# A change to a kernel

A Trainium2 kernel in raw Bass. Each change is traced through the code before it is run; then its result is given, and at the end why.

## The inputs

From the reference program:

~~~python
D_MODEL = 2048
BATCH = 1
SEQ = 512
DEPTH = 1
DEC_BATCH = 8
DEC_SEQ = 8
PAST_LEN = 2048
PAGE_SIZE = 128
D_CONV = D_MODEL // 2
CONV_GROUPS = 8
CONV_W = 31
HEAD_DIM = 128
N_HEADS = (D_MODEL // 2) // HEAD_DIM
N_KV_HEADS = 2
D_ATTN = N_HEADS * HEAD_DIM
D_MIX = D_CONV + D_ATTN
KV_W = N_KV_HEADS * HEAD_DIM
N_IDX_HEADS = 16
IDX_DIM = 64
TOPK_MAX = 256
Q_BLOCK = 128
ROPE_THETA = 10000.0
D_FF = 5632
FFN_CONV_W = 3
EPS = 1e-6
IN_SIZES = [D_CONV, D_CONV, D_ATTN, KV_W, KV_W, N_IDX_HEADS * IDX_DIM, IDX_DIM, N_IDX_HEADS]
IN_SPLITS = [sum(IN_SIZES[:i + 1]) for i in range(len(IN_SIZES) - 1)]
N_IN = sum(IN_SIZES)
kernel_name = 'hymba_conformer_dsa_convffn_step'
_drawn_inputs = setup_inputs
def setup_inputs(seed: int = 0) -> dict:
    key = jax.random.key(seed)
    ks = jax.random.split(key, 32)
    f32 = jnp.float32
    nrm = lambda k, shp, s: jax.random.normal(k, shp, f32) * s
    n_pages = PAST_LEN // PAGE_SIZE
    n_used = DEC_BATCH * n_pages
    n_pool = n_used + max(1, n_used // 4)
    page_table = jax.random.permutation(ks[0], n_pool)[:n_used].reshape(DEC_BATCH, n_pages).astype(jnp.int32)
    D = D_MODEL
    return {
        'x_prompt': nrm(ks[1], (BATCH, SEQ, D), 1.0),
        'x_sample': nrm(ks[2], (DEC_BATCH, DEC_SEQ, D), 1.0),
        'cache_k': nrm(ks[3], (DEPTH, n_pool, PAGE_SIZE, N_KV_HEADS, HEAD_DIM), 1.0),
        'cache_v': nrm(ks[4], (DEPTH, n_pool, PAGE_SIZE, N_KV_HEADS, HEAD_DIM), 1.0),
        'cache_kidx': nrm(ks[5], (DEPTH, n_pool, PAGE_SIZE, IDX_DIM), 1.0),
        'state_conv': nrm(ks[6], (DEPTH, DEC_BATCH, CONV_W - 1, D_CONV), 0.5),
        'state_ffn': nrm(ks[7], (DEPTH, DEC_BATCH, FFN_CONV_W - 1, 2 * D_FF), 1.0),
        'page_table': page_table,
        'c_prompt': nrm(ks[8], (BATCH, D), 1.0),
        'c_sample': nrm(ks[9], (DEC_BATCH, D), 1.0),
        'norm1': 1.0 + nrm(ks[10], (DEPTH, D), 0.02),
        'w_ada': nrm(ks[11], (DEPTH, D, 6 * D), 0.5 * D ** -0.5),
        'b_ada': nrm(ks[12], (DEPTH, 6 * D), 0.02),
        'w_in': nrm(ks[13], (DEPTH, D, N_IN), D ** -0.5),
        'g_q': 1.0 + nrm(ks[14], (DEPTH, HEAD_DIM), 0.02),
        'g_k': 1.0 + nrm(ks[15], (DEPTH, HEAD_DIM), 0.02),
        'w_dw_a': nrm(ks[16], (DEPTH, CONV_W, D_CONV), CONV_W ** -0.5),
        'b_dw_a': nrm(ks[17], (DEPTH, D_CONV), 0.02),
        'gn_g': 1.0 + nrm(ks[18], (DEPTH, D_CONV), 0.02),
        'gn_b': nrm(ks[19], (DEPTH, D_CONV), 0.02),
        'g_o': 1.0 + nrm(ks[20], (DEPTH, HEAD_DIM), 0.02),
        'w_out': nrm(ks[21], (DEPTH, D_MIX, D), D_MIX ** -0.5),
        'norm2': 1.0 + nrm(ks[22], (DEPTH, D), 0.02),
        'w_up': nrm(ks[23], (DEPTH, D, 2 * D_FF), D ** -0.5),
        'w_dw_f': nrm(ks[24], (DEPTH, FFN_CONV_W, 2 * D_FF), FFN_CONV_W ** -0.5),
        'b_dw_f': nrm(ks[25], (DEPTH, 2 * D_FF), 0.02),
        'w_down': nrm(ks[26], (DEPTH, D_FF, D), D_FF ** -0.5),
    }
def setup_inputs(seed=0):
    import zlib
    import numpy as np
    out = dict(_drawn_inputs(seed))
    spreads = {}
    factors = {'g_q': 8.0,
     'g_k': 2.809,
     'b_dw_a': 8.0,
     'gn_g': 38.73,
     'gn_b': 37.044,
     'g_o': 27.162,
     'norm2': 7.809,
     'b_dw_f': 8.0}
    for name, (base, spread) in spreads.items():
        noise = np.random.default_rng([zlib.crc32(name.encode()), seed]).standard_normal(out[name].shape)
        drawn = base * np.exp(spread * noise) if base else spread * noise
        out[name] = __import__('jax').numpy.asarray(drawn.astype(out[name].dtype))
    for name, factor in factors.items():
        out[name] = (out[name] * factor).astype(out[name].dtype)
    return out
~~~

## The kernel

This version passes the check below. Parts that the changes do not touch are left out, as marked.

~~~python
import numpy as np
import concourse.bass as bass
from concourse import mybir
from contextlib import ExitStack
F32 = mybir.dt.float32
F32R = mybir.dt.float32r
BF16 = mybir.dt.bfloat16
I32 = mybir.dt.int32
ACT = mybir.ActivationFunctionType
ALU = mybir.AluOpType
AX = mybir.AxisListType
D, SEQ, DB, DS = 2048, 512, 8, 8
NS = DB * DS
T = SEQ + NS
# ... lines 15 to 20 left out
NIH, IDXD = 16, 64
DFF = 5632
FT = DFF // 128
CW = 31
NC = 9
EPS = 1e-6
C_ZA, C_ZG, C_Q, C_K, C_V, C_QI, C_KI = 0, 1024, 2048, 3072, 3328, 3584, 4608
NIN = 4688
NEW = PAST + DS
# ... lines 30 to 36 stand in the diff
U_ADA = 0
U_IDX = U_ADA + 8 * 8
U_MIX = U_IDX + 9 * 2
U_QKV = U_MIX + 8 * 12
U_ADB = U_QKV + 12 * 2
# ... lines 42 to 44 left out
def const_table():
    cols, parts, at = {}, [], 0
# ... lines 47 to 85 left out
    add("ident", np.eye(128, dtype=np.float32))
    rep = np.zeros((NS, DB, 8, 8), np.float32)
    for b in range(DB):
# ... lines 89 to 91 left out
    pos = np.concatenate([np.arange(SEQ), np.tile(PAST + np.arange(DS), DB)]).astype(np.float32)
# ... lines 93 to 98 left out
class Tally:
    def __init__(self, base, i=0, per=0):
        self.base, self.i, self.per = base, i, per
        self.whole = ADA1 if base < U_QKV else ADA1 + ADA2 if base < U_ADB else ADA1 + ADA2 + ADA3
        self.mix = U_MIX <= base < U_QKV
        self.ring = base + (2 if base >= U_QKV else 0)
    def slot(self, k, n):
        assert self.per % n == 0
        if self.mix:
            return k % 2 if k < 4 else 2 + k % 2
        return (self.ring + k) % n
    def turn(self, k, n):
        if self.mix:
            s = self.slot(k, n)
            before = (U_MIX + 3 - s) // 4
            return before + (2 * self.i + k // 2 if k < 4 else 4 * self.i + (k - 4) // 2)
        late = (-8 if (self.ring + k) % n < 2 else 7) if self.base >= U_QKV else 0
        return (self.ring + k) // n + self.i * (self.per // n) + late
    def index(self, k):
        assert not self.mix or k < 4
        return self.base - self.whole + k + self.i * (self.per - 8 if self.mix else self.per)
class Chain:
    def __init__(self, eng, sem):
        self.eng, self.sem, self.n, self.sym, self.held = eng, sem, 0, 0, 0
# ... lines 123 to 125 left out
    def __call__(self, ins):
        self.raise_(ins)
        self.eng.wait_ge(self.sem, self.n + self.sym)
# ... lines 129 to 131 left out
    def catch(self):
        self.eng.wait_ge(self.sem, self.held + self.sym)
    def enter(self, i, start, per):
        self.start_n, self.per = self.n, per
# ... lines 136 to 140 left out
def layer_program(nc, x_prompt, x_sample, cache_k, cache_v, cache_kidx, state_conv, state_ffn, page_table,
# ... lines 142 to 144 left out
    V, A, G = nc.vector, nc.scalar, nc.gpsimd
    mm, tr = nc.tensor.matmul, nc.tensor.transpose
    ctx = ExitStack()
    with ctx:
        def sb(name, shape, dt=F32):
            return ctx.enter_context(nc.sbuf_tensor(name, shape, dt))
        def at(offset, name, shape, dt=F32):
            with ExitStack() as inner:
                if offset:
                    inner.enter_context(nc.sbuf_tensor(f"below_{name}", [128, offset // 4], F32))
                return inner.enter_context(nc.sbuf_tensor(name, shape, dt))
        def sem(name):
            return ctx.enter_context(nc.semaphore(name))
        ident_t = sb("ident", [128, 128])
        ident = ident_t[:, :]
# ... lines 160 to 185 left out
        ptab = sb("ptab", [1, DB * PAGES], I32)
        Osb = tmp[:, :, :].rearrange("p a b -> p (a b)")[:, 0:1024]
        TB = T * 4
        XB = KT * TB
# ... lines 190 to 196 left out
        o_sc = o_tab + 2 * TB
        scP = at(o_sc, "scP", [128, 3, 512])
# ... lines 199 to 202 left out
        cN = at(5 * D * 4 + 4096, "cN", [NC, D])
        rep32 = at(5 * D * 4 + 4096 + D * 4, "rep32", [NS, 512])
        xT = at(o_w, "xT", [128, KT, T])
        qiT = at(o_w, "qiT", [128, 8, T])
        o = o_w + 8 * TB
# ... lines 208 to 214 stand in the diff
        qiD = at(o + 18944 + TB, "qiD", [128, DB, NIH, DS])
        convT = at(o_w, "convT", [128, 8, T])
        hist = at(o, "hist", [128, CW - 1 + SEQ])
        hs = at(o + 2176, "hs", [128, DB, CW - 1 + DS])
        sg = at(o + 3456, "sg", [128, T])
        yb = at(o + 3456 + TB, "yb", [128, 2, T])
        ye = at(o + 3456 + 3 * TB, "ye", [128, SEQ])
        o_st = o + 3456 + 3 * TB + 4 * SEQ
        stN = at(o_st, "stN", [120, 2, 128])
        cvs = at(o_st + 1024, "cvs", [NS, 2, 128])
        prod = at(o_st + 2048, "prod", [128, DB, DS, CW])
        yc = at(o_st + 2048 + 4 * NS * CW, "yc", [128, T])
        qT = at(o, "qT", [128, 8, T])
        kT = at(o + 8 * TB, "kT", [128, 2, T])
        vNat = at(o + 10 * TB, "vNat", [128, 5, 256])
        vv = at(o + 10 * TB + 5120, "vv", [128, 2, T])
# ... lines 231 to 240 left out
        qD = at(o_tab + PADK * 4 + 8192, "qD", [128, DB, NH, DS])
# ... lines 242 to 245 left out
        gL = at(o_c + (GT + 1) * TB, "gL", [128, GT + 1, T], F32R)
        o_f = o_x + KT * TB
        up = at(o_f, "up", [128, 2, 2 + SEQ])
        us = at(o_f + 4128, "us", [128, 2, DB, 2 + DS])
        sF = at(o_f + 4800, "sF", [128, FT * 2, 2 * DB])
        uS = at(o_f + 10432, "uS", [128, 2, 2 * GT, 2 * DB])
# ... lines 252 to 257 left out
        ps_all = ctx.enter_context(nc.psum_tensor("ps", [128, 8, 512], F32))
        def bank(n, rows=128, c0=0, c1=512):
            return ps_all[0:rows, n, c0:c1]
        def pair(n, rows=128):
            return ps_all[0:rows, n:n + 2, 0:TH]
# ... lines 263 to 291 left out
        s_kd = [sem(f"s_kd{n}") for n in range(KID)]
        s_qsw = sem("s_qsw")
        s_kw, s_kwv, s_kit, s_kie, s_kio = [sem(n) for n in ("s_kw", "s_kwv", "s_kit", "s_kie", "s_kio")]
        s_is, s_ir, s_ia = sem("s_is"), sem("s_ir"), sem("s_ia")
        s_dt, s_de, s_ds, s_dr, s_da = [sem(n) for n in ("s_dt", "s_de", "s_ds", "s_dr", "s_da")]
# ... lines 297 to 326 left out
        def by8(ap):
            return ap.rearrange("p (b t) -> p b t", t=DS)
        def w(eng, s, v):
            if not isinstance(v, int) or v > 0:
                eng.wait_ge(s, v)
        def rows(ap, tiles):
            return ap.rearrange("(k p) n -> p k n", k=tiles)
        def turns(eng, start, end, body, chain=None, per=0):
            body(start)
            if end - start > 1:
                with eng.Fori(start + 1, end) as i:
                    if chain:
                        chain.enter(i, start + 1, per)
                    body(i)
                if chain:
                    chain.leave(end - start - 1)
        def pages_of(eng, dst, cache, b, p0, n, s):
            for k in range(n):
# ... lines 345 to 353 stand in the diff
                sp.wait_ge(s_lo, n + 1)
            def multiplied(n):
                sp.wait_ge(s_au, n + 1)
            def weight(u, k, src, width):
                sp.dma_start(raw[:, u.slot(k, 4), :].rearrange("p (k n) -> p k n", n=width), src)\
                    .then_inc(s_raw[u.slot(k, 4)], 16)
            def chunk(u, k, mat, col, width=128, before=None):
                for h in range(2):
                    if before:
                        before(h)
                    else:
                        taken(u.index(k + h) - 4)
                    s = u.slot(k + h, 4)
                    sp.dma_start(raw[:, s, 0:8 * width].rearrange("p (k n) -> p k n", n=width),
                                 rows(mat[h * 1024:h * 1024 + 1024, bass.ds(col, width)], 8)).then_inc(s_raw[s], 16)
            def ada(u, k, nb, before):
                for m in range(8):
                    before(m)
                    weight(u, k + m, rows(w_ada[0, m * 256:m * 256 + 256, bass.ds(nb * 512, 512)], 2), 512)
            win, wout, wup, wdn = w_in[0], w_out[0], w_up[0], w_down[0]
            sp.dma_start(cN[0:1, :], c_prompt).then_inc(s_c, 16)
            sp.dma_start(cN[1:NC, :], c_sample).then_inc(s_c, 16)
            ada(Tally(U_ADA), 0, 4, lambda m: multiplied(m - 4) if m >= 4 else None)
            with sp.Fori(1, 4) as i:
                ada(Tally(U_ADA, i, 8), 0, i + 4, lambda m: multiplied(i * 8 + m - 4))
            with sp.Fori(4, 8) as i:
                ada(Tally(U_ADA, i, 8), 0, i - 4, lambda m: multiplied(i * 8 + m - 4))
            for c in range(2):
                chunk(Tally(U_IDX), 2 * c, win, C_QI + 128 * c, before=lambda h: multiplied(ADA1 - 4 + 2 * c + h))
            with sp.Fori(1, 4) as i:
                for c in range(2):
                    chunk(Tally(U_IDX, i, 4), 2 * c, win, i * 256 + (C_QI + 128 * c))
            chunk(Tally(U_IDX), 16, win, C_KI, 80)
            sp.wait_ge(s_pt, 16)
            sp.wait_ge(s_X, KT)
            for n in range(0, KID, 2):
# ... lines 390 to 398 left out
            for n in range(KID, 32, 2):
                kid_load(sp, n)
            def half(u, k, h, mat, col):
                s = u.slot(k, 4)
                sp.dma_start(raw[:, s, :].rearrange("p (k n) -> p k n", n=128),
                             rows(mat[h * 1024:h * 1024 + 1024, col:col + 128], 8)).then_inc(s_raw[s], 16)
            def ada_part(u, k, m, nb):
                weight(u, k, rows(w_ada[0, m * 256:m * 256 + 256, nb * 512:nb * 512 + 512], 2), 512)
            def mix_weight(n):
                i, q = n // 4, n % 4
                u = Tally(U_MIX, i, 12)
                taken(u.index(q) - 2)
                half(u, q, q % 2, win, i * 128 + (C_ZG, C_ZA)[q // 2])
            def mix_ada(n):
                i, q = n // 4, n % 4
                u = Tally(U_MIX, i, 12)
                for m in (2 * q, 2 * q + 1):
                    if n:
                        multiplied(ADA1 + 8 * i + m - 2)
                    else:
                        taken(u.index(0) - 4 + m)
                    ada_part(u, 4 + m, m, i + 8)
            w(sp, s_scD, 1)
            mix_weight(0)
            mix_weight(1)
            mix_ada(0)
# ... lines 425 to 430 stand in the diff
                    sp.dma_start(stN[:, :, :], state_conv[0].rearrange("b r c -> (b r) c")[:, i * 128:i * 128 + 128]
                                 .rearrange("(h p) c -> p h c", h=2)).then_inc(s_stn, 16)
                mix_ada(n)
            nat = [(nk_p, nk_s, 0), (nk_p, nk_s, 1), (nv_p, nv_s, 0), (nv_p, nv_s, 1)]
            def kv_out(n):
                dp, ds_, g = nat[n]
                sp.wait_ge(s_ve, n + 1)
                src_p = stage[:, :] if n < 2 else vNat[:, 0:4, g * 128:g * 128 + 128]
                src_s = kS[:, :] if n < 2 else vNat[0:NS, 4, g * 128:g * 128 + 128]
                if n < 2:
                    src_p = src_p.rearrange("p (n d) -> p n d", d=HD)
                sp.dma_start(dp[0, 0, :, g, :].rearrange("(n p) d -> p n d", p=128), src_p).then_inc(s_vo, 16)
# ... lines 443 to 451 stand in the diff
                    kv_out(c - 3)
            for n in range(2, 4):
                kv_out(n)
            def k_pages(n):
                w(sp, s_ktt, 2 * (n - 3))
                if n == 2:
                    sp.wait_ge(s_oe, 4)
                pages_of(sp, lambda k: k_slot(n)[:, k, :], cache_k, n // 4, n % 4 * 4, 4, s_kp[n % 4])
            for n in range(8):
                ada(Tally(U_ADB + 8 * n), 0, 16 + n, lambda m: taken(Tally(U_OUT).index(m) - 4) if n == 0 and m < 4
                    else multiplied(ADA1 + ADA2 + 8 * n + m - 4))
                if n == 0:
                    sp.wait_ge(s_used, Tally(U_OUT).index(0) + 2)
                if n in (1, 2):
                    k_pages(n - 1)
            for n in range(2, 4 * DB):
                k_pages(n)
            sp.wait_ge(s_doe, DB)
            for n in range(5):
                w(sp, s_x2t, 4 * (n - 1))
                src = x_prompt[0, n * 128:n * 128 + 128, :] if n < 4 else x_sample.rearrange("b t d -> (b t) d")
                sp.dma_start(xN2[0:128 if n < 4 else NS, n % 2, :], src).then_inc(s_x2[n % 2], 16)
            for c in range(2):
                chunk(Tally(U_OUT), 2 * c, wout, 128 * c, before=lambda h: multiplied(ADA1 + ADA2 + ADA3 - 4 + 2 * c + h))
            with sp.Fori(1, 8) as i:
                for c in range(2):
                    chunk(Tally(U_OUT, i, 4), 2 * c, wout, i * 256 + 128 * c)
            def up_units(u, k, g, j, rows_of=None):
                for v in range(2):
                    def before(h):
                        taken(u.index(k + 2 * v + h) - 4)
                        if rows_of is not None and h + v == 0:
                            rows_ready(rows_of)
                    chunk(u, k + 2 * v, wup, g * (GT * 128) + (v * DFF + j * 128), before=before)
            def down_unit(u, k, g, m):
                taken(u.index(k) - 4)
# ... lines 488 to 532 left out
        def _(pool):
            G.memset(ones[:, :], 1.0).then_inc(s_ready, 1)
            G.memset(csT[:, :, NC:], 0.0).then_inc(s_ready, 1)
            def lo(u, k, n, width=1024):
                for m in range(k, k + n):
                    pool.wait_ge(s_hi, u.index(m) + 1)
# ... lines 539 to 557 left out
            lo(Tally(U_QKV), 0, 4)
            conv_rows(7)
            with pool.Fori(1, 6) as i:
                lo(Tally(U_QKV, i, 4), 0, 4)
            pool.wait_ge(s_used, Tally(U_OUT).index(0) + 2)
            for b in range(DB):
                w(pool, s_dv, b - 1)
                pages_of(pool, lambda k: Vp[:, b % 2, k, :], cache_v, b, 0, PAGES, s_vp[b % 2])
# ... lines 566 to 572 left out
        def _(act):
            act.dma_start(cst[:, :], consts[:, 0:n_small]).then_inc(s_cst, 16)
            a = cols["ident"][0]
            act.dma_start(ident, consts[:, a:a + 128]).then_inc(s_cst, 16)
# ... lines 577 to 580 left out
            for r, src, n in vec:
                act.dma_start(vN[r:r + n, 0, :], src.rearrange("(r c) -> r c", c=128)).then_inc(s_vec, 16)
# ... lines 583 to 590 left out
            for n in range(5):
                src = x_prompt[0, n * 128:n * 128 + 128, :] if n < 4 else x_sample.rearrange("b t d -> (b t) d")
                act.dma_start(xN[0:128 if n < 4 else NS, n, :], src).then_inc(s_x[n], 16)
# ... lines 594 to 599 left out
            def hi(u, k, n=1, width=1024):
                for m in range(k, k + n):
                    act.wait_ge(s_raw[u.slot(m, 4)], (u.turn(m, 4) + 1) * 16)
                    act.wait_ge(s_used, u.index(m) + 1)
# ... lines 604 to 641 left out
                operand_hi(0, 4 * n + 2, 4 * n + 4)
            hi(Tally(U_IDX), 2, 2)
            with act.Fori(1, 4) as i:
                hi(Tally(U_IDX, i, 4), 0, 4)
            hi(Tally(U_IDX), 16, 2, 640)
# ... lines 647 to 660 stand in the diff
                A.activation(row, row, ACT.Silu, scale=vT[:, 0, bass.ds(i + GN_G, 1)], bias=vT[:, 0, bass.ds(i + GN_B, 1)])\
                    .then_inc(s_cv, 1)
            def squares(i):
                act.wait_ge(s_mu, i + 1)
                A.activation(sq[:, 0, 0:SEQ], bank(6), ACT.Square)
# ... lines 666 to 680 left out
            def state_in(i):
                act.wait_ge(s_stt, i + 1)
                w(act, s_ps, 3 * (i - 1) + 1)
                A.activation(hs[:, :, 0:CW - 1], bank(5, 128, 0, 240).rearrange("p (b r) -> p b r", b=DB), ACT.Copy).then_inc(s_ste, 1)
            def mix(i):
# ... lines 686 to 701 left out
                act.wait_ge(s_used, u.index(1) + 3)
# ... lines 703 to 706 left out
                else:
                    hi(Tally(U_QKV), 0)
# ... lines 709 to 718 left out
            u = Tally(U_QKV)
# ... lines 720 to 741 left out
            for u in range(34):
# ... lines 743 to 750 left out
                S = (u // 8 + 1) * 128
                act.wait_ge(s_mx, u + 1)
                w(act, s_pt_, u - 1)
                A.activation(Pm[:, u % 2, 0:S], bank(u % 2, 128, 0, S), ACT.Exp, bias=small[:, 0, u % 8:u % 8 + 1],
                             accum_out=small[:, 1 + 6 * (u // 8 % 2), u % 8:u % 8 + 1]).then_inc(s_ex, 1)
            for b in range(DB + 1):
                if b < DB:
                    l = 5 * (b % 2)
                    act.wait_ge(s_dm, b + 1)
                    A.activation(Pd[:, 0:PAST], ps_all[0:NS, 4:8, :], ACT.Exp, bias=small[0:NS, 4, 0:1],
# ... lines 761 to 767 left out
            act.wait_ge(s_doe, DB)
            for k in range(KT):
                src = convT[:, k, :] if k < 8 else qT[:, k - 8, :]
                A.activation(XH[:, k, :], src, ACT.Copy).then_inc(s_mh, 1)
# ... lines 772 to 780 left out
            for half in range(2):
                act.wait_ge(s_snt, half + 1)
                if half == 0:
                    A.activation(sF[:, :, :].rearrange("p (h i) r -> p i h r", i=SN_T)[:, 0:8],
                                 ps_all[:, 4:6, :].rearrange("p a (i h r) -> p (a i) h r", h=8, r=16), ACT.Copy).then_inc(s_sne, 1)
# ... lines 786 to 794 left out
            def up_evac(u, k, g, j, v):
                e = 8 * g + 2 * j + v
                ch = g * GT + (j + v * FT)
                act.wait_ge(s_used, u.index(k) + 3)
# ... lines 799 to 810 left out
                A.activation(by8(tmp[:, v, SEQ:T]), us[:, v, :, 0:DS], ACT.Identity, bias=bias, scale=tap).then_inc(s_t0, 1)
# ... lines 812 to 885 left out
        def _(pe):
            pe.sem_inc(s_used, 2)
            def unit(u, m, dst, k0, first, last, width=128, kts=8, k_from=0, nn=0, stride=None, opH=None, opL=None, inc=True,
# ... lines 889 to 891 left out
                for k in range(k_from, kts):
# ... lines 893 to 896 left out
                    for wt, x in ((h, opH), (h, opL), (l, opH)):
                        for t in range(2):
                            st = first and k == 0 and wt is h and x is opH
                            sp_ = last and k == kts - 1 and wt is l
                            ins = mm(dst[:, t, :], wt, x(k0 + k, t), start=st, stop=sp_)
# ... lines 902 to 906 left out
            def gemm(u, k, slot, rows_=128, operand_from=None, quarter=None, middle=None, last_quarter=None):
                for m in range(2):
                    pe.wait_ge(s_lo, u.index(k + m) + 1)
# ... lines 910 to 923 left out
            def ada_unit(u, k, m, bk=4):
                s = u.slot(k + m, 4)
                pe.wait_ge(s_raw[s], (u.turn(k + m, 4) + 1) * 16)
                for kt in (2 * m, 2 * m + 1):
                    g = 32 * (kt % 4)
                    ins = mm(ps_all[g:g + 32, bk, :], csT[:, kt, :], raw[:, s, kt % 2 * 512:kt % 2 * 512 + 512],
                             start=kt < 4, stop=kt >= KT - 4)
                ins.then_inc(s_au, 1)
            def ada_sum(nth, bk=5):
                pe.wait_ge(s_adr, nth + 1)
                w(pe, s_ade, nth)
                for j in range(4):
                    ins = mm(bank(bk, 128, j * NC, j * NC + NC), adr[:, j * 128:j * 128 + 128], cc("fold"),
# ... lines 937 to 940 left out
            for k in range(KT):
                ins = tr(bank(6, 128, k * NC, k * NC + NC), cN[:, k * 128:k * 128 + 128], ident[0:NC, 0:NC])
# ... lines 943 to 945 left out
            for n, r in enumerate(vrows):
                if n == 4:
                    pe.wait_ge(s_cTe, 1)
                ins = tr(bank(7 if n < 4 else 6, 128, n % 4 * 128, n % 4 * 128 + r), vN[0:r, n, :], ident[0:r, 0:r])
# ... lines 950 to 953 left out
            for n in range(20):
# ... lines 955 to 960 left out
                for j in range(4):
                    c = (4 * q + j) * 128
                    ins = tr(bank(n % 4, 128, j * 128, j * 128 + r), xN[0:r, tt, c:c + 128], ident[0:r, 0:r])
                ins.then_inc(s_xt, 1)
            def sums(between):
                for k in range(KT):
# ... lines 967 to 969 left out
                    for t in range(2):
                        ins = mm(bank(6 + t, 128, 0, TH), ones[:, :], sq[:, k % 2, t * TH:t * TH + TH],
# ... lines 972 to 978 left out
            def rot64(c):
                pe.wait_ge(s_tmp, c + 1)
                w(pe, s_rope, c)
                for t in range(2):
                    ins = mm(bank(6 + t, 128, 0, TH), cc("rot64"), tmp[:, c % 2, t * TH:t * TH + TH], start=True, stop=True)
# ... lines 984 to 987 left out
            with pe.Fori(1, 4) as i:
                for c in range(2):
# ... lines 990 to 993 left out
                    for t in range(2):
                        ins = mm(bank(6 + t, 128, 0, TH), cc("rot64"), tmp[:, 1 - c, t * TH:t * TH + TH],
# ... lines 996 to 1001 left out
            for n in range(4):
                mm(bank(2, 128, n * 16, n * 16 + 16), tmp[0:80, 0, n * 128:n * 128 + 128], cc("selw", 80), start=True, stop=True)
            ins = mm(bank(2, 128, 64, 128), cc("expw", 80), tmp[0:80, 0, SEQ:T], start=True, stop=True)
            ins.then_inc(s_kw, 1)
            pe.wait_ge(s_rope, 8)
            for p in (0, 64):
                ins = mm(ps_all[p:p + 64, 1, :], ident[:, 64 - p:128 - p], qiT[:, :, SEQ:T], start=True, stop=True)
            ins.then_inc(s_qsw, 1)
            for t in range(2):
                mm(bank(4 + t, 128, 0, TH), cc("dup", 80), tmp[0:80, 0, t * TH:t * TH + TH], start=True, stop=True)
            for t in range(2):
                ins = mm(bank(6 + t, 128, 0, TH), cc("duprot", 80), tmp[0:80, 0, t * TH:t * TH + TH], start=True, stop=True)
            ins.then_inc(s_rot, 1)
            pe.wait_ge(s_rope, 9)
            for n in range(5):
                r = 128 if n < 4 else NS
                ins = tr(bank(3, r, n * 64, n * 64 + 64), kiT[0:64, n * 128:n * 128 + r], ident[0:64, 0:64])
            ins.then_inc(s_kit, 1)
# ... lines 1020 to 1062 stand in the diff
                w(pe, s_yn, i)
                mm(bank(6), cen[:, :], yb[:, i % 2, 0:SEQ], start=True, stop=True)
                mm(bank(7, 128, 0, NS), cen[:, :], yb[:, i % 2, SEQ:T], start=True, stop=True).then_inc(s_mu, 1)
            def column_sums(slot, done, bk):
                for n in range(5):
                    r = 128 if n < 4 else NS
                    ins = mm(bank(bk, r, 400 + n, 401 + n), sq[:, slot, n * 128:n * 128 + r], ones[:, 0:1], start=True, stop=True)
                ins.then_inc(done, 1)
            def spread(slot, bk):
                for n in range(5):
                    r = 128 if n < 4 else NS
                    ins = mm(bank(bk + n // 4, 128, n % 4 * 128, n % 4 * 128 + r), rs[0:r, slot, n:n + 1].to_broadcast([r, 128]),
                             ident[0:r, 0:r], start=True, stop=True)
# ... lines 1076 to 1082 left out
            def part(u, k, slot, m):
                pe.wait_ge(s_lo, u.index(k) + 1)
                unit(u, k, pair(2 * slot), m * 8, m == 0, m == 1, opH=XHt, opL=XLt)
            def last_rows(i):
                pe.wait_ge(s_ade, i + 9)
                pe.wait_ge(s_a, i + 1)
                mm(bank(5, NS, 64, 192), yS[:, :], ident, start=True, stop=True)
                tr(bank(5, 30, 192, 320), hist[:, SEQ:], ident).then_inc(s_at, 1)
            def state_in(i):
                pe.wait_ge(s_stn, 16 * (i + 1))
                w(pe, s_ae, i)
                for h in range(2):
                    ins = tr(bank(5, 128, h * 120, h * 120 + 120), stN[:, h, :], ident[0:120, 0:120])
# ... lines 1096 to 1127 left out
            def rot(m):
                pe.wait_ge(s_tmp, 10 + (m if m < 2 else m + 2))
                for t in range(2):
                    ins = mm(bank(6 + t, 128, 0, TH), rotG[:, 1 if m < 2 else 0, :], tmp[:, m % 2, t * TH:t * TH + TH],
# ... lines 1132 to 1140 left out
            def natural(src):
                for n in range(4):
                    tr(bank(6, 128, n * 128, n * 128 + 128), src[:, n * 128:n * 128 + 128], ident)
                tr(bank(7, NS, 0, 128), src[:, SEQ:T], ident).then_inc(s_vt, 1)
            u = Tally(U_QKV)
# ... lines 1146 to 1186 left out
            def logits(u):
                blk, h = u // 8, u % 8
                S = (blk + 1) * 128
# ... lines 1190 to 1192 left out
                out = bank(u % 2, 128, 0, S)
                if blk:
                    mm(out, identB[:, :], biasP[:, blk - 1, 0:S], start=True, stop=False)
                else:
                    mm(out, identB[:, :], triB[:, :], start=True, stop=False)
                mm(out, qT[:, h, blk * 128:blk * 128 + 128], kT[:, h // 4, 0:S], start=False, stop=True).then_inc(s_lg, 1)
# ... lines 1199 to 1244 left out
            def d_logits(b):
                pe.wait_ge(s_kte, 8 * b + 8)
                for ch in range(5):
                    S = 512 if ch < 4 else NS
# ... lines 1249 to 1282 left out
            for b in range(DB):
# ... lines 1284 to 1290 left out
                tr(bank(0, 128, 256, 320), Osb[0:NS, 0:128], ident[0:64, 0:64]).then_inc(s_dot, 1)
# ... lines 1292 to 1326 left out
            def state_rows(g, par):
# ... lines 1328 to 1330 left out
                tr(bank(5, 4 * GT, 128, 256), uP[:, par, :, :].rearrange("p q r -> p (q r)"), ident).then_inc(s_fot, 1)
# ... lines 1332 to 1335 left out
            def down(u, k, g, par, m, kts=GT, k_from=0):
                gh = lambda kk, t: gH[:, slot_of(par, kk), t * TH:t * TH + TH]
                gl = lambda kk, t: gL[:, slot_of(par, kk), t * TH:t * TH + TH]
                pe.wait_ge(s_lo, u.index(k) + 1)
# ... lines 1340 to 1368 left out
            def y_tr(n):
                pe.wait_ge(s_dy, 16 * 10 + n + 3)
                w(pe, s_ye, n - 1)
                for t in range(4):
                    tr(bank(n % 2, 128, t * 128, t * 128 + 128), x1T[:, n, t * 128:t * 128 + 128], ident)
                tr(bank(4 + n % 2, NS, 0, 128), x1T[:, n, SEQ:T], ident).then_inc(s_yt, 1)
# ... lines 1375 to 1389 left out
        def _(dve):
            link = Chain(dve, s_dve)
            TT, TS, STT = V.tensor_tensor, V.tensor_scalar, V.scalar_tensor_tensor
# ... lines 1393 to 1397 left out
            V.tensor_copy(identB[:, :], ident)
            TS(cen[:, :], ident, -1.0 / 128, None, ALU.add)
            V.tensor_copy(repB[:, :], rep32[:, :])
            TS(triB[:, :], cc("tri"), -1.0, BLOCKED, ALU.is_lt, ALU.mult)
# ... lines 1402 to 1411 left out
            TS(rotG[:, 0, :], cc("rot128"), v0(G_Q), None, ALU.mult)
            TS(rotG[:, 1, :], cc("rot128"), v0(G_K), None, ALU.mult)
            def x_in(n, bk, s_in, s_out, to=xT):
# ... lines 1415 to 1417 left out
                V.tensor_copy(to[:, 4 * q:4 * q + 4, tt * 128:tt * 128 + r],
# ... lines 1419 to 1421 left out
            def modulation(norm, sc):
                link(STT(modA[:, :, :], adaT[:, sc:sc + KT, :], 1.0, norm().unsqueeze(2).to_broadcast([128, KT, NC]),
                         ALU.add, ALU.mult))
            def operand(n0, sh, scaled):
                at0 = n0 * 2 * KT
                for k in range(KT + 1):
                    if scaled and k % 4 == 0 and k < KT:
                        dve.wait_ge(s_ade, 5 + k // 4)
                    if k < KT:
                        t = tmp[:, k % 2, :]
                        src = xT[:, k, :] if scaled else x1T[:, k, :]
                        if not scaled:
                            link(TT(t, src, rstd[:, :], ALU.mult))
                            src = t
                        TS(t[:, 0:SEQ], src[:, 0:SEQ], modA[:, k, 0:1], adaT[:, sh + k, 0:1], ALU.mult, ALU.add)
                        link(TT(by8(t[:, SEQ:T]), by8(src[:, SEQ:T]), modA[:, k, 1:].unsqueeze(2).to_broadcast([128, DB, DS]),
                                ALU.mult))
                        TT(by8(t[:, SEQ:T]), by8(t[:, SEQ:T]), adaT[:, sh + k, 1:].unsqueeze(2).to_broadcast([128, DB, DS]),
# ... lines 1440 to 1459 left out
            def evac(unit_done, slot, rows_=128, to=tmp):
                dve.wait_ge(s_used, unit_done + 3)
                V.tensor_copy(halves(to[0:rows_, slot, :]), pair(2 * slot, rows_)).then_inc(s_tmp, 1)
            dve.wait_ge(s_tab, 16)
            evac(Tally(U_IDX).index(1), 0)
            evac(Tally(U_IDX).index(3), 1)
            with dve.Fori(1, 4) as i:
                link.enter(i, 1, 2)
                for c in range(2):
                    rope64(c, 2 * i + (c - 1), qiT[:, bass.ds(2 * i + (c - 2), 1), :].rearrange("p a t -> p (a t)"))
                    dve.wait_ge(s_rope, 2 * i + (c - 1))
                    evac(Tally(U_IDX, i, 4).index(2 * c + 1), c)
                link.leave(3)
            rope64(0, 7, qiT[:, 6, :])
            dve.wait_ge(s_rope, 7)
            evac(Tally(U_IDX).index(17), 0, 80)
            rope64(1, 8, qiT[:, 7, :])
            dve.wait_ge(s_rope, 8)
            for_sample = lambda q: q[:, :, SEQ:T].rearrange("p c (b t) -> p b c t", t=DS)
            dve.wait_ge(s_qsw, 1)
            by_head = qiD[:, :, :, :].rearrange("p b (c o) t -> p b c o t", o=2)
            for p, o_ in ((0, 0), (64, 1)):
                for b in range(DB):
                    own, sw = qiT[p:p + 64, :, SEQ + 8 * b:SEQ + 8 * b + 8], bank(1).rearrange("p (c n) -> p c n", c=8)
# ... lines 1484 to 1488 left out
            link(V.memset(W8[:, :, :], 0.0))
            for b in range(DB):
                last = TT(W8[:, b, b * 8:b * 8 + 8], m1[:, b * 8:b * 8 + 8], cc("tmask"), ALU.mult)
# ... lines 1492 to 1495 left out
            TT(kiT[:, :], sq[:, 0, :], rstd[:, :], ALU.add).then_inc(s_rope, 1)
            dve.wait_ge(s_kit, 1)
            V.tensor_copy(stage[:, 0:256], bank(3, 128, 0, 256))
            V.tensor_copy(kS[:, 0:64], bank(3, NS, 256, 320)).then_inc(s_kie, 1)
            for n in range(48):
                j, h = n // 16, n % 16
                S = (j + 2) * 128
# ... lines 1503 to 1521 stand in the diff
            TT(scD[:, PAST:NEW], bank(5, NS, 0, DS), cc("tri8", NS), ALU.add).then_inc(s_scD, 1)
            dve.wait_ge(s_scD, 1)
            def bearer():
                V.memset(dum[:, :], 0.0)
            def take_prompt():
                bearer()
                for j in range(3):
                    last = V.max(out=mx8[:, j, :], in_=scP[:, j, 0:(j + 2) * 128])
                link(last)
                bearer()
                for j in range(3):
                    s = scP[:, j, 0:(j + 2) * 128]
                    last = V.match_replace(out=s, in_to_replace=mx8[:, j, :], in_values=s, imm_value=TAKEN)
                link(last)
            def take_sample():
                bearer()
                link(V.max(out=mx8[0:NS, 3, :], in_=scD[:, :]))
                bearer()
                link(V.match_replace(out=scD[:, :], in_to_replace=mx8[0:NS, 3, :], in_values=scD[:, :], imm_value=TAKEN))
# ... lines 1541 to 1548 left out
            def windows():
                a = hs[:, :, :]
                return bass.AP(a.tensor, a.offset, [list(a.ap[0]), list(a.ap[1]), [1, DS], [1, CW]])
            def mix(i):
                u = Tally(U_MIX, i, 12)
                dve.wait_ge(s_used, u.index(3) + 3)
# ... lines 1555 to 1564 left out
                taps = taps.unsqueeze(1).unsqueeze(1).to_broadcast([128, DB, DS, CW])
                TS(even, hist[:, 0:SEQ], w_tap(i, 0), bias, ALU.mult, ALU.add).then_inc(s_pe_, 1)
                TS(odd, hist[:, 1:1 + SEQ], w_tap(i, 1), None, ALU.mult).then_inc(s_po, 1)
                for k in range(2, CW):
# ... lines 1569 to 1575 left out
                    if k == 8:
                        dve.wait_ge(s_ps, 3 * i + 2)
                        TS(own, own, bias, None, ALU.add).then_inc(s_ps, 1)
                    if k == 14 and i:
                        inverse(0, s_vsq, i)
                    if k == 22 and i == 7:
                        evac(Tally(U_QKV).index(1), 0)
                    if k == 26 and i:
                        norm_group(i - 1)
                    if k % 2 == 0:
                        dve.wait_ge(s_pe_, 16 * i + k // 2)
                        STT(even, hist[:, k:k + SEQ], w_tap(i, k), even, ALU.mult, ALU.add).then_inc(s_pe_, 1)
                    else:
                        dve.wait_ge(s_po, 15 * i + k // 2)
                        STT(odd, hist[:, k:k + SEQ], w_tap(i, k), odd, ALU.mult, ALU.add).then_inc(s_po, 1)
                dve.wait_ge(s_pe_, 16 * i + 16)
                dve.wait_ge(s_po, 15 * i + 15)
# ... lines 1593 to 1598 stand in the diff
                mix(i)
            def rope(m):
                slot = m % 2
                dve.wait_ge(s_rot, m + 10)
                dve.wait_ge(s_qq, m + 1)
                link.hold(STT(tmp[:, slot, :], tmp[:, slot, :], v0(G_K if m < 2 else G_Q), COS, ALU.mult, ALU.mult))
# ... lines 1605 to 1617 left out
            u = Tally(U_QKV)
            evac(u.index(3), 1)
            for n in range(3):
                take_prompt()
            take_sample()
            evac(u.index(5), 0, to=vv)
# ... lines 1624 to 1627 left out
            take_sample()
            for c in range(3, 13):
                if c < 7:
                    take_prompt()
                elif c < 12:
                    take_sample()
# ... lines 1634 to 1644 left out
                if c < 12:
                    take_sample()
                rope(c - 3)
                head(c - 3)
                if c < 12:
                    evac(u.index(2 * c + 1), c % 2, to=vv if c == 3 else tmp)
            dve.wait_ge(s_used, Tally(U_OUT).index(0) + 2)
            for j in range(3):
                S = (j + 2) * 128
                last = TS(biasP[:, j, 0:S], scP[:, j, 0:S], TAKEN_LIM, BLOCKED, ALU.is_ge, ALU.mult)
# ... lines 1655 to 1659 left out
            def o_norm(blk):
# ... lines 1661 to 1665 left out
                o = ps_all[:, b0:b0 + 2, :].rearrange("p a (h d) -> p (a h) d", h=4)
# ... lines 1667 to 1673 left out
            def o_out(blk):
                b0 = 4
                dve.wait_ge(s_ot, blk + 1)
                o = ps_all[:, b0:b0 + 2, :].rearrange("p a (h d) -> p (a h) d", h=4)
                TS(qT[:, :, blk * 128:blk * 128 + 128], o, go, None, ALU.mult).then_inc(s_oe, 1)
# ... lines 1679 to 1683 left out
            for s in range(32 + 4):
# ... lines 1685 to 1688 left out
                if 0 <= s - 1 < 32:
                    u = s - 1
                    S = (u // 8 + 1) * 128
                    dve.wait_ge(s_pt_, u + 1)
                    w(dve, s_pv, u - 1)
                    V.tensor_copy(PTs[:, u % 2, 0:S], bank(2 + u % 2, 128, 0, S)).then_inc(s_pe, 1)
                if s >= 9 and (s - 9) % 8 == 0:
# ... lines 1696 to 1702 stand in the diff
            TT(by8(biasD[:, PAST:PADK]), by8(cc("own", NS)), b8[:, :].unsqueeze(1).to_broadcast([NS, 8, 8]), ALU.add)
            V.tensor_copy(qD[:, :, :, :], for_sample(qT)).then_inc(s_bias, 1)
            def key_out(b):
                for q in range(4):
                    for g in range(2):
# ... lines 1708 to 1712 left out
            def d_max(b):
                dve.wait_ge(s_dl, b + 1)
                V.tensor_reduce(out=sm(4, 1), in_=ps_all[0:NS, 4:8, :], axis=AX.XY, op=ALU.max, negate=True)
# ... lines 1716 to 1720 left out
            for b in range(DB):
# ... lines 1722 to 1729 left out
                if b + 1 < DB:
# ... lines 1731 to 1735 left out
                link(TS(Osb[0:NS, 0:128], bank(0, NS, 128, 256), sm(5, 2), None, ALU.mult))
# ... lines 1737 to 1740 left out
                TS(Osb[0:NS, 0:128], Osb[0:NS, 0:128], sm(5, 4), None, ALU.mult).then_inc(s_dn, 1)
                if b + 2 < DB:
                    key_out(b + 2)
                dve.wait_ge(s_dot, b + 1)
                TS(qT[:, :, SEQ + 8 * b:SEQ + 8 * b + 8], bank(0, 128, 256, 320).rearrange("p (h t) -> p h t", t=DS),
                   go, None, ALU.mult).then_inc(s_doe, 1)
            for k in range(KT):
                src = convT[:, k, :] if k < 8 else qT[:, k - 8, :]
                dve.wait_ge(s_mh, k + 1)
                TT(XL[:, k, :], src, XH[:, k, :].bitcast(F32), ALU.subtract).then_inc(s_X, 1)
# ... lines 1751 to 1754 left out
            def residual(n, slot, gate, done, s_out):
                a, b_ = bank(2 * slot, 128, 0, TH), bank(2 * slot + 1, 128, 0, SEQ - TH)
                gp = adaT[:, bass.ds(n + gate, 1), 0:1].rearrange("p a c -> p (a c)")
                gs = adaT[:, bass.ds(n + gate, 1), 1:NC].rearrange("p a c -> p (a c)").unsqueeze(2).to_broadcast([128, DB, DS])
                row = x1T[:, bass.ds(n, 1), :].rearrange("p a t -> p (a t)")
                link.hold(TT(by8(yS[:, :]), by8(bank(2 * slot + 1, 128, SEQ - TH, TH)), gs, ALU.mult))
                STT(row[:, 0:TH], a, gp, row[:, 0:TH], ALU.mult, ALU.add)
                STT(row[:, TH:SEQ], b_, gp, row[:, TH:SEQ], ALU.mult, ALU.add)
# ... lines 1763 to 1765 left out
            with dve.Fori(0, 8) as i:
                link.enter(i, 0, 2)
                for c in range(2):
                    dve.wait_ge(s_used, Tally(U_OUT, i, 4).index(2 * c + 1) + 3)
# ... lines 1770 to 1778 left out
            def conv3(g, j, v, par):
                e = 8 * g + 2 * j + v
                ch = g * GT + (j + v * FT)
                tap = lambda k: vT[:, 5 + k, bass.ds(ch, 1)]
# ... lines 1783 to 1786 left out
                link.hold(STT(pa, up[:, v, 1:1 + SEQ], tap(1), pa, ALU.mult, ALU.add))
                link(STT(sa, us[:, v, :, 1:1 + DS], tap(1), sa, ALU.mult, ALU.add))
                V.tensor_copy(uS[:, par, v * GT + j, :].rearrange("p (b r) -> p b r", r=2), us[:, v, :, DS:])
                V.tensor_copy(uP[:, par, v * GT + j, :], up[:, v, SEQ:])
                STT(pa, up[:, v, 2:2 + SEQ], tap(2), pa, ALU.mult, ALU.add)
                STT(sa, us[:, v, :, 2:2 + DS], tap(2), sa, ALU.mult, ALU.add).then_inc(s_c3, 1)
# ... lines 1793 to 1805 left out
            def down_out(u, k, g, n):
                if n % 2 == 0:
                    dve.wait_ge(s_dq, 8 * g + (n // 2 + 1))
                else:
                    dve.wait_ge(s_used, u.index(k + n // 2) + 3)
# ... lines 1811 to 1863 left out
~~~

## The check

Each version is built for the chip and then run in the instruction-level simulator with its race detector on. The run must end, and the outputs must be finite and agree with the reference within bounds. A version can fail by a data race, a semaphore race, a deadlock, NaN or inf, wrong values, a read of memory that it has not written, or a refusal by the build. The simulator fills memory that was never written with NaN and refuses most reads of bytes that still belong to an earlier tile.

## Change 1, to the kernel above

~~~diff
--- before.py
+++ after.py
@@ -30,7 +30,6 @@
 PADK = PAST + NS
 K_PROMPT, K_DEC = 128, 256
 OUTSIDE, TAKEN, TAKEN_LIM, BLOCKED = -1e38, -3e38, -2e38, -1e30
-SCORE_BANKS = (4, 6, 7)
 KID = 8
 NG, GT = 11, 4
 SN_T = 11
@@ -208,7 +207,7 @@
         kid = at(o, "kid", [128, KID, 4, IDXD])
         kiT = at(o + 8192, "kiT", [128, T])
         kTb = at(o + 8192 + TB, "kTb", [128, 4, 256])
-        rel = at(o + 12288 + TB, "rel", [128, 2, 512])
+        rel = at(o + 25344, "rel", [128, 4, 512])
         W8 = at(o + 16384 + TB, "W8", [128, DB, NS])
         wN = at(o + 18432 + TB, "wN", [128, 4, 16])
         m1 = at(o + 18688 + TB, "m1", [128, NS])
@@ -345,9 +344,12 @@
                 pg = eng.value_load(ptab[0:1, b * PAGES + p0 + k:b * PAGES + p0 + k + 1], min_val=0, max_val=POOL - 1)
                 eng.dma_start(dst(k), cache[0, bass.ds(pg, 1)].rearrange(
                     "a s g d -> s (a g d)" if len(cache.shape) == 5 else "a s d -> s (a d)")).then_inc(s, 16)
+        def part_of(t):
+            return (t // 8 + t % 2 * 4, t % 8 // 2) if t < 32 else ((t - 32) // 2 + t % 2 * 4, 5)
         def kid_load(eng, n):
             w(eng, s_dt, n - KID + 1)
-            pages_of(eng, lambda k: kid[:, n % KID, (0, 2, 1, 3)[k], :], cache_kidx, n // 4, n % 4 * 4, 4, s_kd[n % KID])
+            b, ch = part_of(n)
+            pages_of(eng, lambda k: kid[:, n % KID, (0, 2, 1, 3)[k], :], cache_kidx, b, ch * 4, 4, s_kd[n % KID])
         @block.sync
         def _(sp):
             def taken(n):
@@ -425,6 +427,9 @@
             for n in range(1, 32):
                 if n < 31:
                     mix_weight(n + 1)
+                else:
+                    taken(Tally(U_QKV).index(0) - 2)
+                    half(Tally(U_QKV), 0, 0, win, C_K)
                 if n % 4 == 1:
                     i = n // 4
                     w(sp, s_stt, i)
@@ -443,9 +448,11 @@
                 sp.dma_start(ds_[0, :, :, g, :].rearrange("b t d -> (b t) d"), src_s).then_inc(s_vo, 16)
             u = Tally(U_QKV)
             n = ADA1 + ADA2
-            before = [lambda: taken(u.index(0) - 2), lambda: taken(u.index(0) - 1), lambda: multiplied(n - 2), lambda: multiplied(n - 1)]
-            for c in range(4):
-                chunk(u, 2 * c, win, C_K + 128 * c, before=(lambda h: before[2 * c + h]()) if c < 2 else None)
+            taken(u.index(0) - 1)
+            half(u, 1, 1, win, C_K)
+            chunk(u, 2, win, C_K + 128, before=lambda h: multiplied(n - 2 + h))
+            for c in range(2, 4):
+                chunk(u, 2 * c, win, C_K + 128 * c)
             for c in range(8):
                 chunk(u, 2 * c + 8, win, C_Q + 128 * c)
                 if c in (3, 4):
@@ -647,14 +654,17 @@
             for n in range(48):
                 S = (n // 16 + 2) * 128
                 act.wait_ge(s_is, n + 1)
-                w(act, s_ia, n - 1)
-                A.activation(rel[:, n % 2, 0:S], bank(6 + n % 2, 128, 0, S), ACT.Relu).then_inc(s_ir, 1)
+                w(act, s_ia, n - 3)
+                A.activation(rel[:, n % 4, 0:S], bank(4 + n % 4, 128, 0, S), ACT.Relu).then_inc(s_ir, 1)
             act.wait_ge(s_ia, 48)
-            for x in range(72):
-                t, a, n = (x // 2, x % 2 * 256, 256) if x < 64 else (x - 32, 0, DS)
-                act.wait_ge(s_ds, x + 1)
-                w(act, s_da, t - 1)
-                A.activation(rel[:, t % 2, a:a + n], bank(SCORE_BANKS[x % 3], 128, 0, n), ACT.Relu).then_inc(s_dr, 1)
+            for p in range(20):
+                act.wait_ge(s_ds, 2 * p + 2 if p < 16 else p + 17)
+                w(act, s_da, 2 * p - 2)
+                to, src = rel[:, 2 * p % 4:2 * p % 4 + 2, :], ps_all[:, 6:8, :].rearrange("p j (a c) -> p a j c", a=2)
+                if p < 16:
+                    A.activation(to.rearrange("p a (j c) -> p a j c", j=2), src, ACT.Relu).then_inc(s_dr, 1)
+                else:
+                    A.activation(to[:, :, 0:DS], src[:, :, 0, 0:DS], ACT.Relu).then_inc(s_dr, 1)
             def silu_conv(i):
                 act.wait_ge(s_yn, i + 1)
                 row = convT[:, bass.ds(i, 1), :].rearrange("p a t -> p (a t)")
@@ -1020,43 +1030,50 @@
             for n in range(48):
                 j, h = n // 16, n % 16
                 S, p = (j + 2) * 128, h % 2 * 64
-                w(pe, s_ir, n - 1)
-                mm(bank(6 + n % 2, 128, 0, S), qiT[p:p + 64, h // 2, (j + 1) * 128:(j + 2) * 128], kiT[p:p + 64, 0:S],
+                if n % 2 == 0:
+                    w(pe, s_ir, n - 2)
+                mm(bank(4 + n % 4, 128, 0, S), qiT[p:p + 64, h // 2, (j + 1) * 128:(j + 2) * 128], kiT[p:p + 64, 0:S],
                    start=True, stop=True).then_inc(s_is, 1)
             pe.wait_ge(s_kie, 1)
             pe.wait_ge(s_kwv, 1)
             pe.wait_ge(s_ir, 48)
-            def k_tr(t):
-                pe.wait_ge(s_kd[t % KID], 64 * (t // KID + 1))
-                w(pe, s_de, t)
-                for k in range(2):
-                    ins = tr(bank(5, 128, k * 128, k * 128 + 128),
-                             kid[:, t % KID, 2 * k:2 * k + 2, :].rearrange("p a d -> p (a d)"), ident)
-                ins.then_inc(s_dt, 1)
-            def d_score(t):
-                for j in range(2 if t < 32 else 1):
-                    x = 2 * t + j if t < 32 else 32 + t
-                    w(pe, s_dr, x - 2)
-                    b, p = (t // 4 if t < 32 else t - 32), 64 * j
-                    if j == 0 and t < 32:
-                        pe.wait_ge(s_de, t + 1)
-                    keys = kTb[p:p + 64, t % 4, :] if t < 32 else kiT[0:64, SEQ + 8 * b:SEQ + 8 * b + 8]
-                    mm(bank(SCORE_BANKS[x % 3], 128, 0, 256 if t < 32 else DS), qiD[p:p + 64, b, :, :].rearrange("p c t -> p (c t)"),
-                       keys, start=True, stop=True).then_inc(s_ds, 1)
+            def k_tr(p):
+                w(pe, s_de, p)
+                for t in (2 * p, 2 * p + 1):
+                    pe.wait_ge(s_kd[t % KID], 64 * (t // KID + 1))
+                    for k in range(2):
+                        c = t % 2 * 256 + k * 128
+                        ins = tr(bank(4, 128, c, c + 128), kid[:, t % KID, 2 * k:2 * k + 2, :].rearrange("p a d -> p (a d)"), ident)
+                    ins.then_inc(s_dt, 1)
+            def d_score(p):
+                w(pe, s_dr, p)
+                for t in (2 * p, 2 * p + 1):
+                    b, a = part_of(t)[0], t % 2 * 256
+                    for j in range(2 if t < 32 else 1):
+                        r, n = 64 * j, 256 if t < 32 else DS
+                        keys = kTb[r:r + 64, t % 4, :] if t < 32 else kiT[0:64, SEQ + 8 * b:SEQ + 8 * b + 8]
+                        ins = mm(bank(6 + j, 128, a, a + n), qiD[r:r + 64, b, :, :].rearrange("p c t -> p (c t)"), keys,
+                                 start=True, stop=True)
+                        if t % 2:
+                            ins.then_inc(s_ds, 1)
             def d_sum(t):
-                b, ch = (t // 4, t % 4) if t < 32 else (t - 32, 5)
+                b, ch = part_of(t)
                 S = 512 if t < 32 else DS
-                pe.wait_ge(s_dr, 2 * t + 2 if t < 32 else t + 33)
-                mm(bank(ch, NS, 0, S), W8[:, b, :], rel[:, t % 2, 0:S], start=(b == 0), stop=(b == DB - 1)).then_inc(s_da, 1)
+                g = 32 * (b // 4)
+                pe.wait_ge(s_dr, t // 2 + 1)
+                mm(ps_all[g:g + 32, ch, 0:S], W8[:, b, g:g + 32], rel[:, t % 4, 0:S], start=(b % 4 == 0), stop=(b % 4 == 3))\
+                    .then_inc(s_da, 1)
             k_tr(0)
-            for t in range(40):
-                if t + 1 < 32:
-                    k_tr(t + 1)
-                d_score(t)
-                if t == 33:
-                    pe.wait_ge(s_de, 32)
-                if t:
-                    d_sum(t - 1)
+            for p in range(20):
+                if p + 1 < 16:
+                    k_tr(p + 1)
+                if p < 16:
+                    pe.wait_ge(s_de, p + 1)
+                d_score(p)
+                if p:
+                    d_sum(2 * p - 2)
+                    d_sum(2 * p - 1)
+            d_sum(38)
             d_sum(39)
             def group_center(i):
                 pe.wait_ge(s_y, i + 1)
@@ -1503,19 +1520,18 @@
                 dve.wait_ge(s_ir, n + 1)
                 wt = wN[:, j + 1, h:h + 1]
                 if h == 0:
-                    TS(scP[:, j, 0:S], rel[:, n % 2, 0:S], wt, None, ALU.mult).then_inc(s_ia, 1)
+                    TS(scP[:, j, 0:S], rel[:, n % 4, 0:S], wt, None, ALU.mult).then_inc(s_ia, 1)
                 else:
-                    STT(scP[:, j, 0:S], rel[:, n % 2, 0:S], wt, scP[:, j, 0:S], ALU.mult, ALU.add).then_inc(s_ia, 1)
+                    STT(scP[:, j, 0:S], rel[:, n % 4, 0:S], wt, scP[:, j, 0:S], ALU.mult, ALU.add).then_inc(s_ia, 1)
                 dve.wait_ge(s_ia, n + 1)
             for j in range(3):
                 dg = scP[:, j, (j + 1) * 128:(j + 2) * 128]
                 last = TT(dg, dg, cc("tri"), ALU.add)
             link(last)
-            for t in range(32):
-                dve.wait_ge(s_dt, t + 1)
-                if t >= 4:
-                    dve.wait_ge(s_ds, 2 * t - 6)
-                V.tensor_copy(kTb[:, t % 4, :], bank(5, 128, 0, 256)).then_inc(s_de, 1)
+            for p in range(16):
+                dve.wait_ge(s_dt, 2 * p + 2)
+                w(dve, s_ds, 2 * p - 2)
+                V.tensor_copy(kTb[:, 2 * p % 4:2 * p % 4 + 2, :], bank(4).rearrange("p (a c) -> p a c", a=2)).then_inc(s_de, 1)
             dve.wait_ge(s_da, 40)
             for ch in range(4):
                 V.tensor_copy(scD[:, ch * 512:ch * 512 + 512], bank(ch, NS))
@@ -1593,6 +1609,7 @@
                 TT(even, even, odd, ALU.add).then_inc(s_y, 1)
                 if i < 7:
                     take_prompt()
+                    take_sample()
             V.memset(hist[:, 0:CW - 1], 0.0)
             dve.wait_ge(s_tab, 32)
             for i in range(8):
@@ -1696,7 +1713,7 @@
                     o_norm((s - 9) // 8)
                 if s >= 10 and (s - 10) % 8 == 0:
                     o_out((s - 10) // 8)
-                if s < 32:
+                if s < 18:
                     take_half(s)
             link(TS(b8[:, :], scD[:, PAST:NEW], TAKEN_LIM, BLOCKED, ALU.is_ge, ALU.mult))
             link(TS(biasD[:, 0:PAST], scD[:, 0:PAST], TAKEN_LIM, BLOCKED, ALU.is_ge, ALU.mult))
~~~

### Trace

1. The hunks in order.
 - Constants: `SCORE_BANKS` goes.
 - `rel` moves to `o + 25344` and grows to `[128, 4, 512]`.
 - `part_of(t)` is new, and `kid_load` takes its b and ch from it.
 - SP loop, n = 31: the first half of QKV unit 0 is loaded early into `raw` slot 0.
 - SP after the loop: the second half, then chunks 2 to 6 of QKV.
 - ACT: prompt relu on banks 4 to 7 with four `rel` slots; decode relu in 20 pairs on banks 6 and 7 (`s_ds`, `s_da`, `s_dr`).
 - PE: prompt scores on four banks; key transposes in bank 4, decode scores in banks 6/7, sums per quadrant in banks 0-3 and 5.
 - DVE: `rel` slot n % 4; 16 paired key copies.
 - DVE: `take_sample()` in the mix loop, and `take_half` only for s < 18.

2. Place of `rel`. TB = 576·4 = 2304. Relative to `o`: kid 0-8192, kiT to 10496, kTb to 14592, W8 18688-20736, wN to 20992, m1 to 21248, qiD 21248 + 4096 = 25344. `rel` takes 25344-33536, starting exactly where qiD ends. `xT` begins at `o_w` = o − 18432 and ends at o + 18432, so it is clear. vNat and vv (23040-32768) overlap `rel`, but belong to the QKV phase. What stands in the last 768 bytes is in lines left out; no total can be formed. No printed line puts a live tile there.

3. Prompt scores on PE: `if n % 2 == 0: w(pe, s_ir, n - 2)`. At n = 4, `s_ir` >= 2 means relu 0 and 1 have left banks 4 and 5, which mm 4 and 5 rewrite. At n = 46, `s_ir` >= 44 covers relu 42 and 43, banks 6 and 7. At n = 0 to 3, were banks 4-7 still being read after the dup and duprot products? `pe.wait_ge(s_rope, 9)` stands before, and that increment is on the op that builds `kiT` from `sq` and `rstd`; the reads in between are in omitted lines, but they feed that op. Row tiles: p = h % 2·64 and bank 4 + n % 4 share parity, so each bank sees one row tile here.

4. `rel` in the prompt phase: ACT waits `s_ia` >= n − 3 for slot n % 4. At n = 4 this is 1, so DVE op 0 has read slot 0. At n = 47 it is 44, so op 43 is done. DVE waits `s_ir` >= n + 1. Closed.

5. `part_of`: t = 0 → (0,0), 1 → (4,0), 7 → (4,3), 8 → (1,0), 31 → (7,3), 32 → (0,5), 39 → (7,5). All 32 page groups and 8 own parts appear once. `kid_load(8)` waits `s_dt` >= 1, which transpose 0 gives; `ins.then_inc(s_dt, 1)` is inside the t loop, so 32 in all, and slot t % 8 is free exactly then. `s_kd` thresholds of 64·(t // 8 + 1) match four DMAs of 16 each.

6. Bank 4 and `kTb`. k_tr(p) waits `s_de` >= p; DVE copy p waits `s_dt` >= 2p + 2. For p = 0 the bank was read by relu 44, closed by `pe.wait_ge(s_ir, 48)`. Copy p writes slots 2p % 4 and the next, last used by d_score(p − 2). `s_ds` gets two per p below 16 (only odd t, j = 0 and 1), so after p − 2 it is 2p − 2, the value waited for. The even t's matmuls come earlier in the PE stream, and the Trainium skill's TensorE page states that MATMULs complete in program order. Could it deadlock? k_tr(p + 1) waits for copy p, which needs d_score(p − 2), issued already. No cycle.

7. Scores in banks 6 and 7. d_score(p) waits `s_dr` >= p, so relu p − 1 has read both banks. j = 0 uses rows 0-63 and bank 6, j = 1 rows 64-127 and bank 7, so no two row tiles meet in a bank. Does `start=True` on columns 256-511 spoil columns 0-255? Per the skill's PSUM page it clears bits, not data, and nothing accumulates there. ACT reads `p a j c`: bank 6 + j, column 256a + c, into `rel[:, 2p % 4 + a, 256j + c]`. kid order (0, 2, 1, 3) puts pages 0,1 in rows 0-63 and 2,3 in rows 64-127, so 256j + c is the token order. The operand is partition plus three free dims, over two banks; a ScalarE read of PSUM is allowed.

8. Counts. ACT waits 2p + 2: p = 15 → 32; then p + 17: 33 at p = 16, 36 at p = 19. PE gives 32 + 4 = 36. `s_da` >= 2p − 2: at p = 2 it is 2 (parts 0, 1 summed); at p = 19 it is 36, met by d_sum(35) in iteration 18. d_sum(t) waits `t // 2 + 1`: t = 39 → 20, the last relu. DVE's `s_da` >= 40: the loop sums 0 to 37, then 38 and 39. Met.

9. Sums. Does cutting 64 columns to 32 lose a product? `W8[:, b, b*8:b*8+8]` is the only nonzero part; b = 3 ends at 32 and b = 4 starts at 32, so slice g:g+32 holds it. Two groups are open in one bank: quadrant 0 (b 0-3) and quadrant 1 (b 4-7). start at b = 4 comes one matmul after b = 0; the PSUM page says the clear covers only the quadrants written, and groups in different quadrants are independent. b % 4 rises in order with t // 8. Bank 5 gets t 32-39 and is free since relu 45. The removed wait on `s_de` 32 guarded the old transpose in bank 5; transposes now use bank 4, so nothing needs it.

10. After the phase, mix work in bank 4 (`ada_unit`) follows PE's own `s_de` >= 16 wait; banks 6/7 follow `s_dr` >= 20. Closed.

11. SP. U_MIX = 82, U_QKV = 178, ring 180: slot(0) = 0, slot(1) = 1. With ADA1 = ADA2 = 64, index(0) = 50; mix n = 30 is unit 48 in slot 0, n = 31 is unit 49 in slot 1. `taken(48)` guards slot 0 and `taken(49)` slot 1. Turns: mix k = 2, i = 7 gives 21 + 14 + 1 = 36; QKV k = 0 gives 45 − 8 = 37, next in line. Does waiting for unit 48 before `mix_ada(31)` hang? Every earlier n waits for unit n − 1 of the mix order before `mix_ada(n)`; at 4i + 3 for i < 7 the same shape holds, and ada 30 is already issued. No new cycle. Rows 0-1024 and 1024-2048 of C_K keep their halves, and `multiplied(n - 2 + h)` equals the old list entries.

12. Top-k rounds for 256 are 32. Before: 1 + 1 + 5 (c 7-11) + 9 (c 3-11) = 16, plus 32 halves = 16. Now 7 + 16 + 18/2 = 32. In the mix loop `scD` is complete after `dve.wait_ge(s_scD, 1)`, and both ops are linked. The last half is s = 17, the closing half of a round if `take_half` alternates, which 32 total supports; its body is left out. Later linked ops in o_norm (s = 25, 33) lie between it and the read of `scD`, if that half is chained.

13. Weighing: no fault was found. The riskiest new access is the quadrant-split sum into banks 0-3, closed by `start=(b % 4 == 0)` on `ps_all[g:g + 32, ch, 0:S]` with the per-quadrant clear. The remaining doubt is the tail of `rel` against unseen tiles, and the body of `take_half`. The forecast is a pass.

Verdict before the run: it passes the check (chance of passing: 87 in 100).

### Result

The version passed the check. It also gave the right result on a Trainium2 chip.

## Why change 1 passed

A near version failed with a data race:

~~~text
PsumBankConflict: PSUM bank conflict (core 0): PE WRITE(ps) and the earlier PE WRITE(ps) both use PSUM bank 6, partitions 0-31, and nothing orders them: the earlier instruction is PE instruction #1249 and engine PE is only synchronized with PE instructions through #1244. PSUM collision: two Tensor Engine matmuls from different row tiles (stationary operands at SBUF partitions 0 and 64, tiling mode 64x128) write the same PSUM bank quadrant (partitions 0-127 and 0-127) without ordering. The PE array runs different row tiles of one tiling mode concurrently; on trn2 this is NRT error 1004 (PSUM_COLLISION) at 4 or more fp32 columns per matmul and silently wrong sums at 1-2 columns.
[cut]
~~~

From that version to this one (the hunks that bear on the fault; one other is left out):

~~~diff
--- before.py
+++ after.py
@@ -658,9 +658,12 @@
                 A.activation(rel[:, n % 4, 0:S], bank(4 + n % 4, 128, 0, S), ACT.Relu).then_inc(s_ir, 1)
             act.wait_ge(s_ia, 48)
-            for t in range(40):
-                S = 512 if t < 32 else DS
-                act.wait_ge(s_ds, t + 1)
-                w(act, s_da, t - 3)
-                A.activation(rel[:, t % 4, 0:S], bank(6 + t % 2, 128, 0, S), ACT.Relu).then_inc(s_dr, 1)
+            for p in range(20):
+                act.wait_ge(s_ds, 2 * p + 2 if p < 16 else p + 17)
+                w(act, s_da, 2 * p - 2)
+                to, src = rel[:, 2 * p % 4:2 * p % 4 + 2, :], ps_all[:, 6:8, :].rearrange("p j (a c) -> p a j c", a=2)
+                if p < 16:
+                    A.activation(to.rearrange("p a (j c) -> p a j c", j=2), src, ACT.Relu).then_inc(s_dr, 1)
+                else:
+                    A.activation(to[:, :, 0:DS], src[:, :, 0, 0:DS], ACT.Relu).then_inc(s_dr, 1)
             def silu_conv(i):
                 act.wait_ge(s_yn, i + 1)
@@ -1043,18 +1046,20 @@
                         ins = tr(bank(4, 128, c, c + 128), kid[:, t % KID, 2 * k:2 * k + 2, :].rearrange("p a d -> p (a d)"), ident)
                     ins.then_inc(s_dt, 1)
-            def d_score(t):
-                w(pe, s_dr, t - 1)
-                b = part_of(t)[0]
-                for j in range(2 if t < 32 else 1):
-                    p, n = 64 * j, 256 if t < 32 else DS
-                    keys = kTb[p:p + 64, t % 4, :] if t < 32 else kiT[0:64, SEQ + 8 * b:SEQ + 8 * b + 8]
-                    ins = mm(bank(6 + t % 2, 128, j * n, j * n + n), qiD[p:p + 64, b, :, :].rearrange("p c t -> p (c t)"),
-                             keys, start=True, stop=True)
-                ins.then_inc(s_ds, 1)
+            def d_score(p):
+                w(pe, s_dr, p)
+                for t in (2 * p, 2 * p + 1):
+                    b, a = part_of(t)[0], t % 2 * 256
+                    for j in range(2 if t < 32 else 1):
+                        r, n = 64 * j, 256 if t < 32 else DS
+                        keys = kTb[r:r + 64, t % 4, :] if t < 32 else kiT[0:64, SEQ + 8 * b:SEQ + 8 * b + 8]
+                        ins = mm(bank(6 + j, 128, a, a + n), qiD[r:r + 64, b, :, :].rearrange("p c t -> p (c t)"), keys,
+                                 start=True, stop=True)
+                        if t % 2:
+                            ins.then_inc(s_ds, 1)
             def d_sum(t):
                 b, ch = part_of(t)
                 S = 512 if t < 32 else DS
                 g = 32 * (b // 4)
-                pe.wait_ge(s_dr, t + 1)
+                pe.wait_ge(s_dr, t // 2 + 1)
                 mm(ps_all[g:g + 32, ch, 0:S], W8[:, b, g:g + 32], rel[:, t % 4, 0:S], start=(b % 4 == 0), stop=(b % 4 == 3))\
                     .then_inc(s_da, 1)
~~~

The easiest place to break is `d_score`. The stationary operand `qiD[r:r + 64, ...]`, r = 64 * j, starts at SBUF partition 0 or 64, so j = 0 and j = 1 are two row tiles; the keys are the moving operand. The Trainium skill's PSUM page says that two TensorE writes from different row tiles of one tiling mode into one bank × quadrant collide. That rule, repeated by the message, decides the case.

The near version wrote `bank(6 + t % 2, 128, j * n, j * n + n)`, so both j went to one bank in disjoint columns with no wait between them. The message names bank 6 and SBUF partitions 0 and 64. The pair is likely j = 0 and j = 1 of one even t; the t is not named.

The passing line is `bank(6 + j, 128, a, a + n)`: row tile 0 always writes bank 6 and row tile 64 always bank 7. The two t of a pair share a bank, but from the same row tile. `w(pe, s_dr, p)` holds each pair until ACT has read the scores of the pair before, and the regrouped Relu read puts the columns back in token order. In the prompt scores, `h` (which picks the rows by `h % 2 * 64`) and the bank `4 + n % 4` have equal parity, so the same separation holds there.

The trace in hindsight. The forecast was right. Step 7 decided it: "no two row tiles meet in a bank", which is what the near version violates. Step 3 made the same test for the prompt scores.

The run and the chip's right result settle, for this version, the doubts on the last 768 bytes of `rel`, on the quadrant-split sums and on the 32 rounds of top-k. Steps 2 and 12 rested on left-out lines (unseen tiles, the body of `take_half`), step 3 partly on the unseen readers after the dup products, and step 11 on the value 64 for ADA1 and ADA2. Step 13 named the quadrant split as the riskiest access; the near run shows the row-tile banks were the nearer edge.

To carry over. When matmuls whose stationary operands start at different SBUF partitions (here 0 and 64) are regrouped over PSUM banks, check that no two row tiles of one tiling mode write one bank × quadrant without a wait or an explicit drain between them, even in disjoint columns.
